# A change to a kernel

A Trainium2 kernel in raw Bass. Each change is traced through the code before it is run; then its result is given, and at the end why.

## The inputs

From the reference program:

~~~python
D_MODEL = 1024
BATCH = 1
SEQ = 256
DEPTH = 2
N_BRANCH = 4
A_HEADS = 4
A_HEAD_DIM = 128
A_WIDTH = A_HEADS * A_HEAD_DIM
IDX_HEADS = 4
IDX_DIM = 64
TOPK_MAX = 256
CB_WIDTH = 512
CB_CONV = 31
CC_WIDTH = 512
CC_CONV = 3
SB_HEADS = 4
SB_HEAD_DIM = 128
SB_WIDTH = SB_HEADS * SB_HEAD_DIM
D_FF = 2816
FFN_CONV = 3
ROPE_THETA = 500000.0
ROT_FRACTION_DIV = 4
BLOCK_Q = 128
NORM_EPS = 1e-6
SPLIT_SIZES = (A_WIDTH, A_WIDTH, A_WIDTH, IDX_HEADS * IDX_DIM, IDX_DIM, IDX_HEADS,
               2 * CB_WIDTH, 3 * CC_WIDTH, 3 * SB_WIDTH, N_BRANCH * D_MODEL)
N_IN = sum(SPLIT_SIZES)
RMS_EPS = 1e-6
Q_BLOCK = 128
MLA_HEADS = 4
MLA_NOPE = 64
MLA_ROPE = 32
MLA_V = 64
MLA_Q_LORA = 256
MLA_KV_LORA = 128
MLA_WIDTH = MLA_HEADS * MLA_V
ROPE_THETA_2 = 10000.0
GDN_HEADS = 4
GDN_DK = 128
GDN_DV = 128
GDN_CONV = 4
GDN_CHUNK = 64
GDN_WIDTH = GDN_HEADS * GDN_DV
MOBA_HEADS = 4
MOBA_DH = 64
MOBA_BLOCK = 256
MOBA_TOPK = 3
MOBA_WIDTH = MOBA_HEADS * MOBA_DH
T5_BUCKETS = 32
def setup_inputs(seed=0):
    out = dict(first_inputs(seed))
    for name, value in second_inputs(seed + 1).items():
        if name != "x":
            out[name + "_2"] = value
    return out
def setup_inputs(seed=0):
    import zlib
    import numpy as np
    out = dict(_drawn_inputs(seed))
    spreads = {}
    factors = {'g_qa': 6.894,
     'g_ka': 6.419,
     'cb_ln_b': 5.441,
     'norm_w_2': 8.0,
     'mla_q_norm_2': 8.0,
     'mla_w_uq_2': 2.901,
     'mla_kv_norm_2': 8.0,
     'gdn_norm_w_2': 8.0,
     't5_table_2': 4.911,
     'final_norm_w_2': 2.782}
    for name, (base, spread) in spreads.items():
        noise = np.random.default_rng([zlib.crc32(name.encode()), seed]).standard_normal(out[name].shape)
        drawn = base * np.exp(spread * noise) if base else spread * noise
        out[name] = __import__('jax').numpy.asarray(drawn.astype(out[name].dtype))
    for name, factor in factors.items():
        out[name] = (out[name] * factor).astype(out[name].dtype)
    return out
~~~

## The kernel

This version passes the check below. Parts that the changes do not touch are left out, as marked.

~~~python
from contextlib import ExitStack
import numpy as np
import concourse.bass as bass
from concourse import mybir
F32 = mybir.dt.float32
I32 = mybir.dt.int32
ALU = mybir.AluOpType
ACT = mybir.ActivationFunctionType
AX = mybir.AxisListType
P = 128
S = 256
D = 1024
L = 2
# ... lines 14 to 17 left out
NSLOT = 3
PART = 2 * 512
NPART = 4
# ... lines 21 to 30 left out
NPL = _at
ROWS = {"g_q": (0, 128), "g_k": (128, 128), "g_ki": (256, 64)}
CN = {}
# ... lines 34 to 38 left out
    CN[_n] = (_at, _w)
    _at += _w
NCN = _at
class Pairs(list):
    pass
class Queue:
    def __init__(self, sem):
        self.sem, self.n, self.ops, self.seen = sem, 0, [], {}
    def wait(self, *tokens):
        for t in tokens:
            if t is None:
                continue
            if isinstance(t, list):
                self.wait(*t)
            elif self.seen.get(id(t[0]), 0) < t[1]:
                self.seen[id(t[0])] = t[1]
                self.ops.append(lambda e, t=t: e.wait_ge(t[0], t[1]))
    def quiet(self, fn):
        self.ops.append(fn)
    def __call__(self, fn, *after):
        self.wait(*after)
        self.n += 1
        self.ops.append(lambda e: fn(e).then_inc(self.sem, 1))
        return (self.sem, self.n)
# ... lines 63 to 65 left out
def build(nc, a, out):
    ctx = ExitStack()
    with ctx:
        def sb(name, shape, dt=F32):
            return ctx.enter_context(nc.sbuf_tensor(name, shape, dt))
        def sem(name):
            return ctx.enter_context(nc.semaphore(name))
# ... lines 73 to 76 left out
        hhi = sb("hhi", [P, 8, S], F32R)
        hlo = sb("hlo", [P, 8, S], F32R)
        cst = sb("cst", [P, NCN])
        par = sb("par", [P, L * NPL])
        onesb = sb("onesb", [P, 128])
        mhalf = sb("mhalf", [P, 1])
        posi = sb("posi", [P, 2], I32)
        posf = sb("posf", [P, 2])
        x = sb("x", [P, 2, D])
        xn = sb("xn", [P, 2, D])
        st = sb("st", [P, 512])
        cs = sb("cs", [P, 2, 48])
        sgb = sb("sgb", [P, 4, S])
        tab = sb("tab", [32, 4])
# ... lines 91 to 98 left out
        def part1(o, n):
            assert o + n <= 18568
            return w1[:, o:o + n]
        def c4(ap):
            return ap.rearrange("p (c s) -> p c s", s=S)
        A1, B1, vAf = part1(0, 1024), part1(1024, 1024), part1(2048, 1024)
# ... lines 105 to 110 left out
        lk0 = c4(part1(8584, 1024))
        lk1 = part1(9608, 512).rearrange("p (h s) -> p h s", s=P)
        glup = part1(10120, 1144).rearrange("p (c s) -> p c s", c=4)
        cacc = c4(part1(11264, 1024))
        ccp = part1(12288, 1032).rearrange("p (c s) -> p c s", c=4)
        gbS, yc = c4(part1(13320, 1024)), c4(part1(14344, 1024))
        rt = part1(14344, 192).rearrange("p (t n) -> p t n", t=2)
# ... lines 118 to 120 left out
        def part2(o, n):
            return w2[:, o:o + n]
        big = part2(0, 8192)
        bufA, bufB, bufC, bufD, bufE, bufF, bufG, bufH, bufI, bufJ = (
            part2(8192 + 1024 * i, 1024) for i in range(10))
# ... lines 126 to 128 left out
        gdp = part2(8192 + 9216, 1036).rearrange("p (r c s) -> p r c s", r=2, c=2)
        wuq = bufD[:, 0:768].rearrange("p (k n) -> p k n", k=2)
        wukv = bufC[:, 0:512]
        gs = xn[:, :, 736:992].rearrange("p t (a d) -> p t a d", a=2)
        halves = lambda b: [b[:, 0:512], b[:, 512:1024]]
        pe, ve, ac, po = (Queue(sem(n)) for n in ("s_pe", "s_dve", "s_act", "s_pool"))
# ... lines 135 to 142 stand in the diff
        def prm(name, layer, a0=0, a1=None):
            o, w = PL[name]
            o += layer * NPL
            return par[:, o + a0:o + (w if a1 is None else a1)]
# ... lines 147 to 149 left out
        def dma(q, dst, src, s, *after):
            q.wait(*after)
            q.quiet(lambda e: e.dma_start(dst, src).then_inc(s, 16))
        ident = con("ident")
# ... lines 154 to 181 left out
                def down(i):
                    for k in range(4 * i, min(4 * i + 4, 22), 2):
                        load(w[:, k:k + 2, :], [(0, 2, 0, 512), (0, 2, 512, 1024)])
# ... lines 185 to 200 left out
        load_list()
        last_part = [max(j for j, p_ in enumerate(parts) if p_[0] == i) for i in range(len(loads))]
        used = [0]
# ... lines 204 to 209 stand in the diff
                dma(sp, ring[:, i % NSLOT, 0:k * n].rearrange("p (k n) -> p k n", k=k), src,
                    s_slot[i % NSLOT], *after)
        def split_part(j):
            i, k0, k1, c0, c1 = parts[j]
            _, k, n = loads[i]
            src = ring[:, i % NSLOT, 0:k * n].rearrange("p (k n) -> p k n", k=k)[:, k0:k1, c0:c1]
            size = (k1 - k0) * (c1 - c0)
# ... lines 217 to 223 stand in the diff
                issue(i + NSLOT, [low_made[j_] for j_, p_ in enumerate(parts[:j + 1]) if p_[0] == i])
        def take():
            j = used[0]
            used[0] += 1
            while cutq[0] <= min(j + NPART - 1, len(parts) - 1) and cutq[0] - NPART < j:
                split_part(cutq[0])
                cutq[0] += 1
            return (j,) + landed.pop(j)
        def done(j, th, tl):
            hi_done[j], lo_done[j] = th, tl
            while cutq[0] <= min(j + NPART, len(parts) - 1):
                split_part(cutq[0])
                cutq[0] += 1
        free = [None] * 8
        turn = {"m": 0, "s": 0}
        def bank(kind):
            b = turn[kind] % 4 + (4 if kind == "s" else 0)
            turn[kind] += 1
            return b, banks[b], free[b]
        def group(o, pairs, *after, start=True, stop=True, tr=False):
            pe.wait(*after)
            tok = None
            for i, (l_, r_) in enumerate(pairs):
                last = i == len(pairs) - 1
                f = (lambda e, l_=l_, r_=r_, i=i, last=last:
                     e.matmul(o, l_, r_, start=start and i == 0, stop=stop and last))
                if last:
                    tok = pe(f)
                else:
                    pe.quiet(f)
            return tok
        def turnover(o, i_, *after):
            k = i_.shape[0]
            return pe(lambda e: e.transpose(o, i_, ident[0:k, 0:k]), *after)
        def vtt(o, i0, i1, op, *after, q=None):
            return (q or ve)(lambda e: e.tensor_tensor(o, i0, i1, op), *after)
        def vts(o, i0, s1, s2, o1, o2, *after, q=None):
            if s2 is None:
                return (q or ve)(lambda e: e.tensor_scalar(o, i0, s1, None, o1), *after)
            return (q or ve)(lambda e: e.tensor_scalar(o, i0, s1, s2, o1, o2), *after)
        def vst(o, i0, s_, i1, o1, o2, *after, q=None):
            return (q or ve)(lambda e: e.scalar_tensor_tensor(out=o, in0=i0, scalar=s_, in1=i1, op0=o1, op1=o2), *after)
        def vcp(o, i_, *after, q=None):
            return (q or ve)(lambda e: e.tensor_copy(o, i_), *after)
        def act(o, i_, f, *after, **kw):
            return ac(lambda e: e.activation(o, i_, f, **kw), *after)
        def half(n):
            return mhalf[:, :].to_broadcast([P, n])
        def bc(ap, shape, ax=1):
            return ap.unsqueeze(ax).to_broadcast(shape)
# ... lines 274 to 276 left out
        def streamed(nparts, src, t_src, chans=None, toks=None, held=None, k0=0, first_=True, final=True,
# ... lines 278 to 282 left out
            for q_ in range(nparts):
                j, wh, wl, th, tl = take()
                kn = wh.shape[1]
                if q_ == 0:
                    pe.wait([h_[2] for h_ in held])
                pe.wait([t_src[c] for c in range(k0 // 2, (k0 + kn + 1) // 2)] if isinstance(t_src, Pairs)
                        else t_src)
                ends = []
                for half_, tok in ((0, th), (1, tl)):
                    pe.wait(tok)
# ... lines 293 to 314 left out
                done(j, ends[0], ends[1])
                k0 += kn
# ... lines 317 to 368 stand in the diff
                cols = slice(512 * nh, 512 * nh + 512)
                q_ = 2 * tb + nh
                ts.append(act(xn[:, tb, cols], x[:, tb, cols], ACT.Square, t_x[q_], scale=1.0 / 32,
                              accum_out=st[:, q_:q_ + 1]))
# ... lines 373 to 375 left out
            for nh in range(2):
                cols = slice(512 * nh, 512 * nh + 512)
                tn[nh, 0] = vts(xn[:, 0, cols], x[:, 0, cols], st[:, 6:7], None, ALU.mult, None, t)
                tn[nh, 1] = act(xn[:, 1, cols], x[:, 1, cols], ACT.Copy, t, scale=st[:, 7:8])
            outs = Pairs()
            for c in range(0, 8, 2):
                b, bk, fr = bank("m")
# ... lines 383 to 389 stand in the diff
                for j in range(2):
                    g = prm(gname, layer, c + j, c + j + 1)
                    tl = vst(hlo[:, c + j], bk[:, j * S:j * S + S], g, hhi[:, c + j],
# ... lines 393 to 396 left out
        def rope(v, nh, half, cos, sin, tmp, t):
            x1, x2 = v[:, :, 0:half], v[:, :, half:2 * half]
            c, s_ = bc(cos, [P, nh, half]), bc(sin, [P, nh, half])
            ts = [vtt(tmp[:, 0], x1, c, ALU.mult, t), vtt(tmp[:, 1], x2, s_, ALU.mult, t),
                  vtt(tmp[:, 2], x2, c, ALU.mult, t), vtt(tmp[:, 3], x1, s_, ALU.mult, t)]
            vtt(x1, tmp[:, 0], tmp[:, 1], ALU.subtract, ts)
            return vtt(x2, tmp[:, 2], tmp[:, 3], ALU.add, ts)
        war_pt = [None, None]
        def attend(lg, qT, kT, V, t_in, t_v, scale, mask, t_mask, outp, so, rowtiles=False, pause=0):
# ... lines 406 to 447 left out
            for tb in range(2):
                b, bk, fr = bank("s")
                t = outp(tb, bk, lambda h, kb: (V(h, kb), pt[tb][kb][:, h, :]), tb + 1,
                         [tp[tb], t_v, fr])
# ... lines 452 to 459 stand in the diff
                    next(ahead[0])
                except StopIteration:
                    ahead.pop(0)
            for _ in range(again):
                if rest:
# ... lines 465 to 468 left out
                    except StopIteration:
                        pass
# ... lines 471 to 476 stand in the diff
            sides = ([], [])
            hh = (hhi, hlo)
            qk = [A1.rearrange("p (h d) -> p h d", h=8), B1.rearrange("p (h d) -> p h d", h=8)]
# ... lines 480 to 483 left out
            rl = mer1[:, 0:4, :]
            lgs = [A1, B1]
# ... lines 486 to 491 stand in the diff
                          res.get("sgb"))
                free[b] = tsg
            held, t = streamed(4, hh, t_h, chans=4, on=go)
# ... lines 495 to 500 left out
            def conv_branch():
# ... lines 502 to 507 left out
                for j in range(31):
                    for c in range(4):
# ... lines 510 to 522 left out
                        else:
                            last[c] = vst(cacc[:, c], glup[:, c, j:j + S], wv, cacc[:, c], ALU.mult, ALU.add,
                                          last[c])
                    if j % 6 != 5:
# ... lines 527 to 545 stand in the diff
                yield
# ... lines 547 to 554 stand in the diff
                ts = [act(sq[:, c], cacc[:, c], ACT.Sigmoid, t, scale=prm("ln_g", l, c, c + 1),
                          bias=prm("ln_b", l, c, c + 1)) for c in range(4)]
                tz = [vts(cacc[:, c], cacc[:, c], prm("ln_g", l, c, c + 1), prm("ln_b", l, c, c + 1),
# ... lines 558 to 568 left out
            def indexer():
                tr_ = []
                for tb in range(2):
                    kx = ibuf[:, tb, 256:320]
                    s0 = 16 + 2 * tb
                    t = act(mk[:, tb, 0:64], kx, ACT.Square, ti[tb], accum_out=st[:, s0:s0 + 1])
                    t = vts(st[:, s0:s0 + 1], st[:, s0:s0 + 1], 1.0 / 64, 1e-6, ALU.mult, ALU.add, t)
                    t = vtt(st[:, s0 + 1:s0 + 2], st[:, s0:s0 + 1], half(1), ALU.pow, t, q=po)
# ... lines 577 to 583 stand in the diff
                for tb in range(2):
                    for hh, n in ((0, 4), (4, 1)):
# ... lines 586 to 637 left out
            def sparse():
                trs = []
                for tb in range(2):
# ... lines 641 to 646 left out
                    t = vtt(st[:, s0 + 8:s0 + 16], st[:, s0:s0 + 8], half(8), ALU.pow, t, q=po)
                    t = vtt(v, v, bc(st[:, s0 + 8:s0 + 16], [P, 8, P], 2), ALU.mult, t)
                    yield
# ... lines 650 to 656 stand in the diff
                for tb in range(2):
                    for hh in (0, 4):
# ... lines 659 to 825 left out
            drain(sides)
            t_x = row_out((hhi, hlo), mprev, t_x)
            t_h = normed_T(l, "g_ffn", t_x)
            z3 = ve(lambda e: e.memset(gpad[:, :, :, 0:2], 0.0), t_x)
# ... lines 830 to 835 stand in the diff
            def down(i6, kn, tf):
                t_nh = [None, None]
                for k in range(0, kn, 2):
# ... lines 839 to 844 stand in the diff
                n = 4 if i6 < 5 else 2
                held, t = streamed(4, hh, t_h, chans=n)
# ... lines 847 to 862 left out
                t1 = act(sg[:, 0:n], y[:, 0:n], ACT.Sigmoid, ty[0:n])
                t1 = vtt(y[:, 0:n], y[:, 0:n], sg[:, 0:n], ALU.mult, t1)
                tf = Pairs()
                for p_, (b, bk, _) in enumerate(held):
                    y2 = y[:, 2 * p_:2 * p_ + 2]
                    free[b] = vtt(y2, y2, bk[:, :].rearrange("p (c s) -> p c s", c=2), ALU.mult, t1, t)
# ... lines 869 to 894 stand in the diff
            dma(ac, bufA[:, 0:128], a["flip"], s_fl)
            for h in range(4):
# ... lines 897 to 903 left out
        def block2(l, t_x):
# ... lines 905 to 1021 left out
                return outp
            zs = big[:, 4 * S:8 * S].rearrange("p (h s) -> p h s", s=S)
            qc = big[:, 8 * S:12 * S].rearrange("p (h s) -> p h s", s=S)
# ... lines 1025 to 1035 stand in the diff
                nst[0] += n
                return st[:, o:o + n]
            beta = cell(8).rearrange("p (t h) -> p t h", t=2)
            gv = cell(8).rearrange("p (t h) -> p t h", t=2)
            gc = cell(8).rearrange("p (t h) -> p t h", t=2)
# ... lines 1041 to 1047 left out
            r3 = cell(8).rearrange("p (t h) -> p t h", t=2)
            cw = cell(8).rearrange("p (t h) -> p t h", t=2)
            ckk = cell(8).rearrange("p (t h) -> p t h", t=2)
            ea = cell(4)
            t4a = cell(8).rearrange("p (t h) -> p t h", t=2)
# ... lines 1053 to 1058 stand in the diff
                t1 = act(t4b, t4b, ACT.Exp, t1, scale=-1.0)
                t1 = act(t4b, t4b, ACT.Ln, t1, bias=1.0)
                t2 = act(ea, prm("alog", l), ACT.Exp)
                t1 = vst(t4a, t4a, 0.0, t4b, ALU.max, ALU.add, t1, t2)
                t1 = vst(gv, t4a, -1.0, bc(ea, [P, 2, 4]), ALU.mult, ALU.mult, t1, t)
# ... lines 1064 to 1079 left out
                yield
            sides[0].append(decay_prep())
            nz = [0]
# ... lines 1083 to 1109 stand in the diff
            Dm = bufH[:, :].rearrange("p (t n) -> p t n", t=2)
            LT = bufI[:, :].rearrange("p (t n) -> p t n", t=2)
            AT = bufJ[:, :].rearrange("p (t n) -> p t n", t=2)
            qg = vc
            TT, Mm = halves(part2(23040, 1024)), halves(bufH)
            T_ = halves(big[:, 4 * S:8 * S])
            BT = halves(yT[:, 2:6].rearrange("p c s -> p (c s)"))
            WT = kc
            U = qc
# ... lines 1119 to 1161 stand in the diff
                    for h in range(4):
                        t = turnover(bk[:, h * P:h * P + P], vc[:, h, tb * P:tb * P + P], fr, res["vc"])
                    v3 = bk[:, :].rearrange("p (h d) -> p h d", h=4)
                    tc = vtt(vb[:, tb].rearrange("p (h d) -> p h d", h=4), v3, bc(beta[:, tb], [P, 4, P], 2),
                             ALU.mult, t)
                    free[b] = tc
# ... lines 1168 to 1208 stand in the diff
                    res["L", tb] = vtt(l3, l3, bc(con("strict"), [P, 4, P]), ALU.mult, tt)
                    yield
                cur = {}
                for lv in range(6):
                    tB = [vtt(BT[tb].rearrange("p (h d) -> p h d", h=4),
                              LT[:, tb].rearrange("p (h d) -> p h d", h=4),
                              bc(con("lv", lv * P, lv * P + P), [P, 4, P]), ALU.mult,
                              res["L", tb], cur.get(("m", tb)), q=po if lv else ve) for tb in range(2)]
                    if lv == 0:
                        id4 = bc(ident, [P, 4, P])
# ... lines 1219 to 1225 stand in the diff
                            free[b] = cur["T", tb]
                            cur["TT", tb] = vtt(TT[tb].rearrange("p (h d) -> p h d", h=4), id4,
                                                BT[tb].rearrange("p (h d) -> p h d", h=4), ALU.subtract, tB[tb])
# ... lines 1229 to 1314 left out
                sq = LT.rearrange("p t n -> p (t n)").rearrange("p (h s) -> p h s", s=S)
                t = act(sq, o4, ACT.Square, to)
                yield
                b, bk, fr = bank("s")
                for tb in range(2):
# ... lines 1320 to 1337 stand in the diff
                    free[b] = t1
                    while "zs" not in res:
# ... lines 1340 to 1375 left out
            ve.wait(res["T_free"])
# ... lines 1377 to 1391 left out
            def rest_of(c):
                if c in (1, 2) and tfin[c] is None:
                    drain(sides)
# ... lines 1395 to 1397 left out
        def both(hv, hg, t_h, go):
            pe.wait([h_[2] for h_ in hv + hg], list(t_h))
            k0 = 0
            for q_ in range(4):
                j, wh, wl, th, tl = take()
                ends = []
                for half_, tok in ((0, th), (1, tl)):
                    pe.wait(tok)
# ... lines 1406 to 1422 left out
                                    pe.quiet(f)
                done(j, ends[0], ends[1])
# ... lines 1425 to 1431 stand in the diff
            t_x = block1(l, t_x)
        for l in range(L):
            t_x = block2(l, t_x)
# ... lines 1435 to 1438 left out
        for tb in range(2):
            t2 = vst(xn[:, tb], x[:, tb], st[:, 4 + tb:5 + tb], fnw, ALU.mult, ALU.mult, t, (s_fn, 16))
            dma(sp, out[0, tb * P:tb * P + P, :], xn[:, tb], s_out, t2)
        sp.wait((s_out, 32))
        sp.wait((s_sc, 16))
# ... lines 1444 to 1493 left out
    ang = np.arange(S, dtype=np.float32)[:, None] * inv2[None, :]
    cc, ss = np.cos(ang.astype(np.float32)), np.sin(ang.astype(np.float32))
    put("rope2", np.concatenate([cc[:P], ss[:P], cc[P:], ss[P:]], 1))
    return c, oh, np.ascontiguousarray(np.eye(P, dtype=np.float32)[::-1])
# ... lines 1498 to 1534 left out
    scratch = nc.dram_tensor("toeplitz", (4, 512), F32, kind="Internal")
# ... lines 1536 to 1541 left out
~~~

## The check

Each version is built for the chip and then run in the instruction-level simulator with its race detector on. The run must end, and the outputs must be finite and agree with the reference within bounds. A version can fail by a data race, a semaphore race, a deadlock, NaN or inf, wrong values, a read of memory that it has not written, or a refusal by the build. The simulator fills memory that was never written with NaN and refuses most reads of bytes that still belong to an earlier tile. The race detector takes semaphore waits and drains, with what follows from them, as order. Queue order serves between TensorE's matmuls and transposes, except in the row-tile case below; on another engine it does not order a compute instruction's write after an earlier compute instruction's read, whatever the distance. It also counts as data races, when nothing orders them, two engines on one PSUM bank and 32-partition quadrant, reads included; two matmuls from different row tiles of one tiling mode into one bank and quadrant; and two Pool instructions in which different Q7 cores both read or both write the same 16 partitions, the cores being counted from each operand's start partition. A wait on an engine's compute instruction covers its earlier compute instructions. Most reads of SBUF or PSUM bytes last written under another tensor's name are refused, padding included.

## Change 1, to the kernel above

~~~diff
--- before.py
+++ after.py
@@ -135,8 +135,8 @@
         sp = Queue(sem("s_sp"))
         s_slot = [sem(f"s_slot{i}") for i in range(NSLOT)]
         s_gn, s_fl = sem("s_gn"), sem("s_fl")
-        s_c, s_p, s_x, s_pos, s_tab, s_sc, s_bi, s_u, s_out, s_fn = (
-            sem(n) for n in ("s_c", "s_p", "s_x", "s_pos", "s_tab", "s_sc", "s_bi", "s_u", "s_out", "s_fn"))
+        s_c, s_p, s_x, s_pos, s_tab, s_sc, s_bi, s_u, s_out, s_fn, s_id = (
+            sem(n) for n in ("s_c", "s_p", "s_x", "s_pos", "s_tab", "s_sc", "s_bi", "s_u", "s_out", "s_fn", "s_id"))
         def con(name, a0=0, a1=None):
             o, w = CN[name]
             return cst[:, o + a0:o + (w if a1 is None else a1)]
@@ -204,6 +204,7 @@
         cutq = [0]
         landed = {}
         hi_done, lo_done, low_made = {}, {}, {}
+        calm = [False]
         def issue(i, *after):
             if i < len(loads):
                 src, k, n = loads[i]
@@ -217,7 +218,7 @@
             h_, l_ = (w_[:, j % NPART, 0:size].rearrange("p (k n) -> p k n", k=k1 - k0) for w_ in (whi, wlo))
             th = act(h_, src, ACT.Copy, (s_slot[i % NSLOT], 16 * (i // NSLOT + 1)), hi_done.get(j - NPART),
                      low_made.get(j - NPART))
-            tl = vtt(l_, src, h_, ALU.subtract, th, lo_done.get(j - NPART), q=po if j % 3 == 1 else ve)
+            tl = vtt(l_, src, h_, ALU.subtract, th, lo_done.get(j - NPART), q=po if calm[0] or j % 3 == 1 else ve)
             landed[j] = (h_, l_, th, tl)
             low_made[j] = tl
             if j == last_part[i]:
@@ -317,52 +318,24 @@
                 if on:
                     on()
             return held, ends[1]
+        assert CN["ident"] == (0, 128)
         dma(sp, x[:, :, :], a["x"][0].rearrange("(t p) d -> p t d", p=P), s_x)
-        dma(sp, cst[:, :], a["consts"], s_c)
-        dma(sp, par[:, :], a["params"], s_p)
+        dma(sp, cst[:, 0:128], a["consts"][:, 0:128], s_id)
         for i in range(NSLOT):
+            if i == 1:
+                dma(sp, par[:, :], a["params"], s_p)
             issue(i)
+        dma(sp, cst[:, 128:NCN], a["consts"][:, 128:NCN], s_c)
         dma(ac, posi[:, :], a["pos"], s_pos)
         dma(ac, tab[:, :], a["t5_table_2"], s_tab)
         dma(ac, A1[0:32, 0:512], a["onehot"], s_tab)
         dma(ac, gains, a["gains"], s_gn)
         GAIN = (s_gn, 16)
-        CST, PAR, XIN = (s_c, 16), (s_p, 16), (s_x, 16)
+        CST, PAR, XIN, IDN = (s_c, 16), (s_p, 16), (s_x, 16), (s_id, 16)
         t_ones = ve(lambda e: e.memset(onesb[:, :], 1.0))
         t_mh = ve(lambda e: e.memset(mhalf[:, :], -0.5))
         z1 = ve(lambda e: e.memset(glup[:, :, 0:30], 0.0))
         z2 = ve(lambda e: e.memset(ccp[:, :, 0:2], 0.0))
-        t = vcp(posf[:, :], posi[:, :], (s_pos, 16))
-        tt_ = None
-        ang, kk, ki, r_ = rt[:, :, 0:24], rt[:, :, 24:48], rt[:, :, 48:72], rt[:, :, 72:96]
-        tw = []
-        for tb in range(2):
-            tw.append(vts(ang[:, tb], con("invf"), posf[:, tb:tb + 1], None, ALU.mult, None, t, CST))
-        MAGIC = 12582912.0
-        TWO = [6.28125, 0.0019350051879882812, 3.019916050561733e-07, 2.0561020951390433e-14]
-        assert abs(sum(TWO) - 2 * np.pi) < 1e-12
-        for which in range(2):
-            o = cs[:, :, 24 * which:24 * which + 24]
-            t = vts(kk, ang, float(1 / (2 * np.pi)), 0.25 if which == 0 else 0.0, ALU.mult, ALU.add, tw, t)
-            t = vts(kk, kk, MAGIC, -MAGIC, ALU.add, ALU.add, t)
-            t = vts(ki, kk, 1 / 4096.0, MAGIC, ALU.mult, ALU.add, t)
-            t = vts(ki, ki, -MAGIC, 4096.0, ALU.add, ALU.mult, t)
-            t = vtt(kk, kk, ki, ALU.subtract, t)
-            src = ang
-            for c in TWO:
-                t = vst(r_, ki, -c, src, ALU.mult, ALU.add, t)
-                t = vst(r_, kk, -c, r_, ALU.mult, ALU.add, t)
-                src = r_
-            if which == 0:
-                t = vts(r_, r_, float(np.pi / 2), None, ALU.add, None, t)
-            t = vts(r_, r_, 3.1415925, -3.1415925, ALU.min, ALU.max, t)
-            t = act(o, r_, ACT.Sin, t)
-        t_cs = t
-        b, bk, _ = bank("s")
-        t = group(bk[0:4, 0:512], [(tab[:, :], A1[0:32, 0:512])], (s_tab, 32))
-        t = vcp(part1(13320, 512)[0:4], bk[0:4, :], t)
-        free[b] = t
-        dma(ac, a["scratch"], part1(13320, 512)[0:4], s_sc, t)
         def normed_T(layer, gname, t_x):
             ts = []
             for tb, nh in ((0, 0), (1, 0), (0, 1), (1, 1)):
@@ -383,7 +356,7 @@
                 for j in range(2):
                     for tb in range(2):
                         tk = turnover(bk[:, j * S + tb * P:j * S + tb * P + P],
-                                      xn[:, tb, (c + j) * P:(c + j + 1) * P], tn[c // 4, tb], fr, CST)
+                                      xn[:, tb, (c + j) * P:(c + j + 1) * P], tn[c // 4, tb], fr, IDN)
                 for j in range(2):
                     g = prm(gname, layer, c + j, c + j + 1)
                     th = act(hhi[:, c + j], bk[:, j * S:j * S + S], ACT.Copy, tk, PAR, scale=g)
@@ -452,8 +425,14 @@
                 war_pt[tb] = t[0]
                 free[b] = t[1]
             yield
+        urgent = []
         def tick(sides):
             ahead, rest = sides
+            if urgent:
+                try:
+                    next(urgent[0])
+                except StopIteration:
+                    urgent.pop(0)
             again = 1 if ahead else 2
             if ahead:
                 try:
@@ -471,6 +450,42 @@
         def drain(sides):
             while sides[0] or sides[1]:
                 tick(sides)
+        def tables(res):
+            t = vcp(posf[:, :], posi[:, :], (s_pos, 16))
+            ang, kk, ki, r_ = rt[:, :, 0:24], rt[:, :, 24:48], rt[:, :, 48:72], rt[:, :, 72:96]
+            tw = []
+            for tb in range(2):
+                tw.append(vts(ang[:, tb], con("invf"), posf[:, tb:tb + 1], None, ALU.mult, None, t, CST))
+            MAGIC = 12582912.0
+            TWO = [6.28125, 0.0019350051879882812, 3.019916050561733e-07, 2.0561020951390433e-14]
+            assert abs(sum(TWO) - 2 * np.pi) < 1e-12
+            for which in range(2):
+                o = cs[:, :, 24 * which:24 * which + 24]
+                t = vts(kk, ang, float(1 / (2 * np.pi)), 0.25 if which == 0 else 0.0, ALU.mult, ALU.add, tw, t)
+                t = vts(kk, kk, MAGIC, -MAGIC, ALU.add, ALU.add, t)
+                t = vts(ki, kk, 1 / 4096.0, MAGIC, ALU.mult, ALU.add, t)
+                t = vts(ki, ki, -MAGIC, 4096.0, ALU.add, ALU.mult, t)
+                t = vtt(kk, kk, ki, ALU.subtract, t)
+                yield
+                src = ang
+                for c in TWO:
+                    t = vst(r_, ki, -c, src, ALU.mult, ALU.add, t)
+                    t = vst(r_, kk, -c, r_, ALU.mult, ALU.add, t)
+                    src = r_
+                if which == 0:
+                    t = vts(r_, r_, float(np.pi / 2), None, ALU.add, None, t)
+                t = vts(r_, r_, 3.1415925, -3.1415925, ALU.min, ALU.max, t)
+                yield
+                t = act(o, r_, ACT.Sin, t)
+            res["cs"] = t
+            yield
+            b, bk, _ = bank("s")
+            t = group(bk[0:4, 0:512], [(tab[:, :], A1[0:32, 0:512])], (s_tab, 32))
+            t = vcp(part1(13320, 512)[0:4], bk[0:4, :], t)
+            free[b] = t
+            yield
+            dma(ac, a["scratch"], part1(13320, 512)[0:4], s_sc, t)
+        at_start = {}
         def block1(l, t_x):
             t_h = normed_T(l, "g_mix", t_x)
             res = {}
@@ -486,6 +501,8 @@
             F = [(fhi[:, r], flo[:, r]) for r in range(2)]
             def go():
                 tick(sides)
+            if l == 0:
+                sides[0].append(tables(at_start))
             held, t = streamed(4, hh, t_h, chans=4, on=go)
             for p_, (b, bk, _) in enumerate(held):
                 tsg = act(sgb[:, 2 * p_:2 * p_ + 2].rearrange("p c s -> p (c s)"), bk[:, :], ACT.Sigmoid, t,
@@ -527,19 +544,22 @@
                         yield
                 add_tap(*made)
                 yield
+                t = vtt(lk0[:, 0:2], cacc[:, 0:2], cacc[:, 2:4], ALU.add, last)
+                t = vtt(lk0[:, 0], lk0[:, 0], lk0[:, 1], ALU.add, t)
                 yield
                 b, bk, fr = bank("s")
-                t = group(bk[:, 0:S], [(onesb[:, :], cacc[:, c]) for c in range(4)], last, fr, t_ones)
+                t = group(bk[:, 0:S], [(onesb[:, :], lk0[:, 0])], t, fr, t_ones)
                 t = vst(cacc, bc(bk[:, 0:S], [P, 4, S]), -1.0 / 512, cacc, ALU.mult, ALU.add, t)
                 free[b] = t
                 sq = lk0
                 t = act(sq, cacc, ACT.Square, t)
+                t = vtt(sq[:, 0:2], sq[:, 0:2], sq[:, 2:4], ALU.add, t, q=po)
+                t = vtt(sq[:, 0], sq[:, 0], sq[:, 1], ALU.add, t, q=po)
                 yield
                 yield
                 b, bk, fr = bank("s")
                 for tb in range(2):
-                    t1 = group(bk[:, tb:tb + 1], [(sq[:, c, tb * P:tb * P + P], onesb[:, 0:1]) for c in range(4)],
-                               t, fr)
+                    t1 = group(bk[:, tb:tb + 1], [(sq[:, 0, tb * P:tb * P + P], onesb[:, 0:1])], t, fr)
                 t = vts(st[:, 12:14], bk[:, 0:2], 1.0 / 512, 1e-6, ALU.mult, ALU.add, t1)
                 free[b] = t
                 t = vtt(st[:, 14:16], st[:, 12:14], half(2), ALU.pow, t, q=po)
@@ -547,8 +567,7 @@
                 yield
                 b, bk, fr = bank("s")
                 for tb in range(2):
-                    t1 = group(bk[:, tb * P:tb * P + P], [(st[:, 14 + tb:15 + tb].to_broadcast([P, P]), ident)],
-                               t, fr)
+                    t1 = turnover(bk[:, tb * P:tb * P + P], st[:, 14 + tb:15 + tb].to_broadcast([P, P]), t, fr)
                 t = vtt(cacc, cacc, bc(bk[:, 0:S], [P, 4, S]), ALU.mult, t1)
                 free[b] = t
                 yield
@@ -577,7 +596,7 @@
                     t = vst(kx, kx, st[:, s0 + 1:s0 + 2], row("g_ki", l), ALU.mult, ALU.mult, t, GAIN)
                     v = ibuf[:, tb, 0:320].rearrange("p (h d) -> p h d", h=5)
                     tmp = mk[:, tb, 0:160].rearrange("p (a h d) -> p a h d", a=4, h=5)
-                    tr_.append(rope(v, 5, 8, cs[:, tb, 16:24], cs[:, tb, 40:48], tmp, [t, t_cs]))
+                    tr_.append(rope(v, 5, 8, cs[:, tb, 16:24], cs[:, tb, 40:48], tmp, [t, at_start["cs"]]))
                 for _ in range(4):
                     yield
                 te = []
@@ -650,7 +669,7 @@
                     vtt(v[:, 0:4], v[:, 0:4], bc(row("g_q", l), [P, 4, P]), ALU.mult, t, GAIN)
                     t = vtt(v[:, 4:8], v[:, 4:8], bc(row("g_k", l), [P, 4, P]), ALU.mult, t, GAIN)
                     tmp = sq.rearrange("p h d -> p (h d)")[:, 0:512].rearrange("p (a h d) -> p a h d", a=4, h=8)
-                    trs.append(rope(v, 8, 16, cs[:, tb, 0:16], cs[:, tb, 24:40], tmp, [t, t_cs]))
+                    trs.append(rope(v, 8, 16, cs[:, tb, 0:16], cs[:, tb, 24:40], tmp, [t, at_start["cs"]]))
                     yield
                 te = []
                 yield
@@ -830,6 +849,7 @@
             acc = [bank("s") for _ in range(4)]
             fre = [None, None]
             pend = None
+            t_xo = [None] * 4
             y = A1.rearrange("p (c s) -> p c s", c=4)
             sg = B1.rearrange("p (c s) -> p c s", c=4)
             lastg = [z3, z3]
@@ -839,6 +859,8 @@
                     for nh in range(2):
                         _, t_nh[nh] = streamed(1, F[i6 % 2], tf, toks=512, held=[acc[nh], acc[2 + nh]], k0=k,
                                          first_=i6 == 0 and k == 0, final=i6 == 5 and k == kn - 2)
+                        if i6 == 5 and k == kn - 2:
+                            add_half(acc, nh, t_nh[nh], t_xo)
                 fre[i6 % 2] = t_nh[1]
                 return t_nh
             for i6 in range(6):
@@ -869,26 +891,31 @@
                     fh, fl = F[i6 % 2]
                     tf.append(split(fh[:, 2 * p_:2 * p_ + 2], fl[:, 2 * p_:2 * p_ + 2], y2, free[b], fre[i6 % 2]))
                 if pend:
+                    calm[0] = i6 == 5
                     down(*pend)
                 pend = (i6, n, tf)
-            return row_add(acc, down(*pend))
-        def row_add(acc, t_nh):
-            t_x = [None] * 4
-            for tb, nh in ((0, 0), (1, 0), (0, 1), (1, 1)):
+            down(*pend)
+            calm[0] = False
+            return t_xo
+        def add_half(acc, nh, t, t_xo):
+            for tb in range(2):
                 b, bk = acc[2 * tb + nh][0:2]
                 xs = x[:, tb, nh * 512:nh * 512 + 512]
-                free[b] = t_x[2 * tb + nh] = vtt(xs, bk[:, :], xs, ALU.add, t_nh[nh])
-            return t_x
+                free[b] = t_xo[2 * tb + nh] = vtt(xs, bk[:, :], xs, ALU.add, t)
         def row_out(src, t_src, t_x, order=(0, 1, 2, 3), before=None, on=None):
             acc = [bank("m") for _ in range(4)]
-            t_nh = [None, None]
+            t_xo = [None] * 4
             for n, c in enumerate(order):
                 if before:
                     before(c)
+                calm[0] = n > 1
                 for nh in range(2):
-                    _, t_nh[nh] = streamed(1, src, t_src[c], toks=512, held=[acc[nh], acc[2 + nh]], k0=2 * c,
+                    _, t = streamed(1, src, t_src[c], toks=512, held=[acc[nh], acc[2 + nh]], k0=2 * c,
                                     first_=n == 0, final=n == 3, on=on)
-            return row_add(acc, t_nh)
+                    if n == 3:
+                        add_half(acc, nh, t, t_xo)
+            calm[0] = False
+            return t_xo
         def bias_tiles(t_x):
             for h in range(4):
                 dma(ac, big[:, h * S:(h + 1) * S], a["toep"][h], s_bi, (s_sc, 16), t_x)
@@ -1025,11 +1052,18 @@
             kc = big[:, 12 * S:16 * S].rearrange("p (h s) -> p h s", s=S)
             vc = big[:, 16 * S:20 * S].rearrange("p (h s) -> p h s", s=S)
             bg = st[:, 128:144].rearrange("p (t n) -> p t n", t=2)
-            held, t = streamed(1, hh, t_h, toks=8)
-            tbg = []
-            for tb, (b, bk, _) in enumerate(held):
-                free[b] = vcp(bg[:, tb], bk[:, 0:8], t)
-                tbg.append(free[b])
+            (b, bk, fr) = bank("m")
+            pe.wait(fr, list(t_h))
+            j, wh, wl, th, tl = take()
+            ends = []
+            for half_, tok in ((0, th), (1, tl)):
+                pe.wait(tok)
+                prs = [((wh, wl)[half_][:, k, :], s_[:, k, :]) for k in range(8)
+                       for s_ in ((hhi, hlo) if half_ == 0 else (hhi,))]
+                ends.append(group(bk[0:8, 0:S], prs, start=half_ == 0, stop=half_ == 1))
+            done(j, *ends)
+            rows8 = part2(23040, S)[0:8]
+            free[b] = t_rows = act(rows8, bk[0:8, 0:S], ACT.Copy, ends[1])
             nst = [160]
             def cell(n):
                 o = nst[0]
@@ -1053,6 +1087,10 @@
             t4b = cell(8).rearrange("p (t h) -> p t h", t=2)
             assert nst[0] <= 512
             def decay_prep():
+                b, bk, fr = bank("s")
+                for tb in range(2):
+                    t = turnover(bk[:, 8 * tb:8 * tb + 8], rows8[:, tb * P:tb * P + P], t_rows, fr)
+                free[b] = tbg = vcp(bg, bk[:, 0:16].rearrange("p (t n) -> p t n", t=2), t)
                 t = act(beta, bg[:, :, 0:4], ACT.Sigmoid, tbg)
                 ta = vtt(t4a, bg[:, :, 4:8], bc(prm("dtb", l), [P, 2, 4]), ALU.add, tbg)
                 t1 = act(t4b, t4a, ACT.Abs, ta)
@@ -1083,27 +1121,41 @@
             lastg = [None, None]
             def conv4(dst, ci, tag):
                 held, t = streamed(4, hh, t_h, chans=4, on=go)
+                te = []
                 for p_, (b, bk, _) in enumerate(held):
-                    r = p_
-                    free[b] = t1 = act(gdp[:, r, :, 3:259], bk[:, :].rearrange("p (c s) -> p c s", c=2), ACT.Copy,
-                                       t, lastg[r], z4)
-                    tj = [t1, t1]
-                    for k4 in range(4):
-                        for j in range(2):
-                            c = 2 * p_ + j
-                            wv = prm("gdn_w", l, (ci + c) * 4 + k4, (ci + c) * 4 + k4 + 1)
-                            if k4 == 0:
-                                tj[j] = vts(dst[:, c], gdp[:, r, j, 0:S], wv, None, ALU.mult, None, tj[j])
-                            else:
-                                tj[j] = vst(dst[:, c], gdp[:, r, j, k4:k4 + S], wv, dst[:, c],
-                                            ALU.mult, ALU.add, tj[j])
-                    lastg[r] = list(tj)
-                    tmp = bufI[:, p_ * 512:p_ * 512 + 512]
-                    d2 = dst[:, 2 * p_:2 * p_ + 2].rearrange("p c s -> p (c s)")
-                    t1 = act(tmp, d2, ACT.Sigmoid, tj, res.get("silu"))
-                    t1 = vtt(d2, d2, tmp, ALU.mult, t1)
-                    res["silu"] = t1
+                    free[b] = t1 = act(gdp[:, p_, :, 3:259], bk[:, :].rearrange("p (c s) -> p c s", c=2), ACT.Copy,
+                                       t, lastg[p_], z4)
+                    te.append(t1)
+                war = res.get("silu")
+                def taps():
+                    tj = [None] * 4
+                    for p_ in range(2):
+                        for k4 in range(4):
+                            for j in range(2):
+                                c = 2 * p_ + j
+                                wv = prm("gdn_w", l, (ci + c) * 4 + k4, (ci + c) * 4 + k4 + 1)
+                                if k4 == 0:
+                                    tj[c] = vts(dst[:, c], gdp[:, p_, j, 0:S], wv, None, ALU.mult, None, te[p_])
+                                else:
+                                    tj[c] = vst(dst[:, c], gdp[:, p_, j, k4:k4 + S], wv, dst[:, c],
+                                                ALU.mult, ALU.add, tj[c])
+                        lastg[p_] = tj[2 * p_:2 * p_ + 2]
+                        if p_ == 0:
+                            yield
+                    tm_ = []
+                    for p_ in range(2):
+                        d2 = dst[:, 2 * p_:2 * p_ + 2].rearrange("p c s -> p (c s)")
+                        tmp = bufI[:, p_ * 512:p_ * 512 + 512]
+                        t1 = act(tmp, d2, ACT.Sigmoid, tj[2 * p_:2 * p_ + 2], war)
+                        tm_.append((d2, tmp, t1))
+                    yield
+                    for d2, tmp, t1 in tm_:
+                        res["silu"] = t1 = vtt(d2, d2, tmp, ALU.mult, t1)
                     res[tag] = t1
+                    yield
+                g = taps()
+                next(g)
+                urgent.append(g)
             ktk = big[:, 20 * S:24 * S].rearrange("p (t n) -> p t n", t=2)
             ke = big[:, 24 * S:28 * S].rearrange("p (t n) -> p t n", t=2)
             vb = big[:, 28 * S:32 * S].rearrange("p (t n) -> p t n", t=2)
@@ -1119,43 +1171,43 @@
             Ut = U.rearrange("p h s -> p (h s)").rearrange("p (t n) -> p t n", t=2)
             Sst = [gs[:, h // 2, h % 2] for h in range(4)]
             def delta():
+                junk = bufH
+                def turned(src, q_, tag, after=None):
+                    out_, tn_ = [], []
+                    for tb in range(2):
+                        b, bk, fr = bank("s")
+                        for h in range(4):
+                            t = turnover(bk[:, h * P:h * P + P], src[:, h, tb * P:tb * P + P], fr, res[tag])
+                        tn_ += [act(junk[:, (4 * tb + h) * P:(4 * tb + h + 1) * P], bk[:, h * P:h * P + P],
+                                    ACT.Square, t, after, accum_out=ss[:, q_, tb, h:h + 1]) for h in range(4)]
+                        free[b] = tn_[-4:]
+                        out_.append((b, bk))
+                    t = vts(ss[:, q_], ss[:, q_], 1e-6, None, ALU.add, None, tn_)
+                    return out_, vtt(rs[:, q_].rearrange("p t h -> p (t h)"), ss[:, q_].rearrange("p t h -> p (t h)"),
+                                     half(8), ALU.pow, t, q=po)
+                while "kc" not in res:
+                    yield
+                kb_, tk_ = turned(kc, 0, "kc")
+                yield
+                yield
+                t1 = vtt(r1, rs[:, 0], beta, ALU.mult, tk_, res["dec"])
+                t4 = vst(cw, r1, -1.0, egc, ALU.mult, ALU.mult, t1)
+                t5 = vtt(ckk, rs[:, 0], edl, ALU.mult, tk_)
+                for tb, (b, bk) in enumerate(kb_):
+                    v3 = bk[:, :].rearrange("p (h d) -> p h d", h=4)
+                    vtt(ktk[:, tb].rearrange("p (h d) -> p h d", h=4), v3, bc(cw[:, tb], [P, 4, P], 2),
+                        ALU.mult, t4)
+                    free[b] = vtt(ke[:, tb].rearrange("p (h d) -> p h d", h=4), v3, bc(ckk[:, tb], [P, 4, P], 2),
+                                  ALU.mult, t5)
+                yield
                 while "qc" not in res:
                     yield
-                sqk, sqq = bufH, part2(23040, 1024)
-                t1 = act(sqk, kc.rearrange("p h s -> p (h s)"), ACT.Square,
-                         res["kc"], res["silu"])
-                t2 = act(sqq, qc.rearrange("p h s -> p (h s)"), ACT.Square, res["qc"])
-                yield
-                yield
-                b, bk, fr = bank("s")
-                for q_, src in ((0, sqk), (1, sqq)):
-                    sv_ = src.rearrange("p (h s) -> p h s", s=S)
-                    for tb in range(2):
-                        for h in range(4):
-                            c = q_ * 8 + tb * 4 + h
-                            t = group(bk[:, c:c + 1], [(sv_[:, h, tb * P:tb * P + P], onesb[:, 0:1])], t1, t2, fr)
-                t = vts(ss.rearrange("p q t h -> p (q t h)"), bk[:, 0:16], 1e-6, None, ALU.add, None, t)
-                free[b] = t
-                t = vtt(rs.rearrange("p q t h -> p (q t h)"), ss.rearrange("p q t h -> p (q t h)"),
-                        half(16), ALU.pow, t, q=po)
-                tq_ = vts(rs[:, 1], rs[:, 1], float(P) ** -0.5, None, ALU.mult, None, t)
-                t1 = vtt(r1, rs[:, 0], beta, ALU.mult, t, res["dec"])
-                t3 = vtt(r3, rs[:, 1], egc, ALU.mult, tq_)
-                t4 = vst(cw, r1, -1.0, egc, ALU.mult, ALU.mult, t1)
-                t5 = vtt(ckk, rs[:, 0], edl, ALU.mult, t)
-                yield
+                _, tq_ = turned(qc, 1, "qc", tk_)
+                yield
+                tq_ = vts(rs[:, 1], rs[:, 1], float(P) ** -0.5, None, ALU.mult, None, tq_)
+                tqq = vtt(r3, rs[:, 1], rs[:, 1], ALU.mult, tq_)
                 tt3 = []
                 for tb in range(2):
-                    b, bk, fr = bank("s")
-                    for h in range(4):
-                        t = turnover(bk[:, h * P:h * P + P], kc[:, h, tb * P:tb * P + P], fr, res["kc"])
-                    v3 = bk[:, :].rearrange("p (h d) -> p h d", h=4)
-                    ta = vtt(ktk[:, tb].rearrange("p (h d) -> p h d", h=4), v3, bc(cw[:, tb], [P, 4, P], 2),
-                             ALU.mult, t, t4)
-                    tb_2 = vtt(ke[:, tb].rearrange("p (h d) -> p h d", h=4), v3, bc(ckk[:, tb], [P, 4, P], 2),
-                               ALU.mult, t, t5)
-                    free[b] = tb_2
-                    yield
                     while "vc" not in res:
                         yield
                     b, bk, fr = bank("s")
@@ -1168,41 +1220,34 @@
                     tt3.append(tc)
                     yield
                 for tb in range(2):
-                    pr_ = []
-                    for vec, mat, dst in ((gv, con("tri"), 0), (r1, ident, 1), (rs[:, 1], ident, 2), (r3, ident, 3)):
-                        b, bk, fr = bank("s")
-                        for h in range(4):
-                            t = group(bk[:, h * P:h * P + P], [(vec[:, tb, h:h + 1].to_broadcast([P, P]), mat)],
-                                      t1, t3, tq_, fr)
-                        if dst == 0:
-                            for h in range(4):
-                                tt = vts(Dm[:, tb, h * P:h * P + P], bk[:, h * P:h * P + P], ngc[:, tb, h:h + 1], 0.0,
-                                         ALU.add, ALU.min, t)
-                            free[b] = tt
-                            tt = act(Dm[:, tb], Dm[:, tb], ACT.Exp, tt)
-                            td = vtt(Dm[:, tb].rearrange("p (h d) -> p h d", h=4),
-                                     Dm[:, tb].rearrange("p (h d) -> p h d", h=4),
-                                     bc(con("tri"), [P, 4, P]), ALU.mult, tt)
-                        elif dst == 1:
-                            tD1 = vtt(LT[:, tb], Dm[:, tb], bk[:, :], ALU.mult, t, td)
-                            free[b] = tD1
-                        elif dst == 2:
-                            tD2 = vtt(AT[:, tb], Dm[:, tb], bk[:, :], ALU.mult, t)
-                            free[b] = tD2
-                        else:
-                            tqg = vtt(qg[:, :, tb * P:tb * P + P], qc[:, :, tb * P:tb * P + P],
-                                      bk[:, :].rearrange("p (h d) -> p h d", h=4), ALU.mult, t, tt3)
-                            free[b] = tqg
-                    yield
-                    for src, dst in ((kc, LT), (qc, AT)):
+                    q4 = lambda v: v.rearrange("p (h d) -> p h d", h=4)
+                    b, bk, fr = bank("s")
+                    for h in range(4):
+                        t = turnover(bk[:, h * P:h * P + P], gc[:, tb, h:h + 1].to_broadcast([P, P]), fr, tq_)
+                    te_ = act(AT[:, tb], bk[:, :], ACT.Exp, t)
+                    for h in range(4):
+                        tt = vts(Dm[:, tb, h * P:h * P + P], bk[:, h * P:h * P + P], ngc[:, tb, h:h + 1], 0.0,
+                                 ALU.add, ALU.min, t)
+                    free[b] = [tt, te_]
+                    tt = act(Dm[:, tb], Dm[:, tb], ACT.Exp, tt)
+                    tqg = vtt(qg[:, :, tb * P:tb * P + P], qc[:, :, tb * P:tb * P + P], q4(AT[:, tb]), ALU.mult,
+                              te_, tt3)
+                    b, bk, fr = bank("s")
+                    for h in range(4):
+                        t = turnover(bk[:, h * P:h * P + P], r1[:, tb, h:h + 1].to_broadcast([P, P]), fr, t1)
+                    yield
+                    td = vtt(q4(Dm[:, tb]), q4(Dm[:, tb]), bc(con("tri"), [P, 4, P]), ALU.mult, tt)
+                    free[b] = tD1 = vtt(LT[:, tb], Dm[:, tb], bk[:, :], ALU.mult, t, td)
+                    yield
+                    for src, dst, dec in ((kc, LT, LT), (qc, AT, Dm)):
                         b, bk, fr = bank("s")
                         for h in range(4):
                             t = group(bk[:, h * P:h * P + P],
                                       [(kc[:, h, tb * P:tb * P + P], src[:, h, tb * P:tb * P + P])], fr)
                         for h in range(4):
                             sl = slice(h * P, h * P + P)
-                            tt = vst(dst[:, tb, sl], bk[:, sl], rs[:, 0, tb, h:h + 1], dst[:, tb, sl],
-                                     ALU.mult, ALU.mult, t, tD1, tD2)
+                            tt = vst(dst[:, tb, sl], bk[:, sl], rs[:, 0, tb, h:h + 1], dec[:, tb, sl],
+                                     ALU.mult, ALU.mult, t, tD1, tqg)
                         free[b] = tt
                     res["A", tb] = tt
                     l3 = LT[:, tb].rearrange("p (h d) -> p h d", h=4)
@@ -1219,7 +1264,7 @@
                         for tb in range(2):
                             b, bk, fr = bank("s")
                             for h in range(4):
-                                t = group(bk[:, h * P:h * P + P], [(BT[tb][:, h * P:h * P + P], ident)], tB[tb], fr)
+                                t = turnover(bk[:, h * P:h * P + P], BT[tb][:, h * P:h * P + P], tB[tb], fr)
                             cur["m", tb] = t
                             cur["T", tb] = vtt(T_[tb].rearrange("p (h d) -> p h d", h=4), id4,
                                                bk[:, :].rearrange("p (h d) -> p h d", h=4), ALU.subtract, t)
@@ -1320,18 +1365,20 @@
                     for h in range(4):
                         t1 = group(bk[:, tb * 4 + h:tb * 4 + h + 1],
                                    [(sq[:, h, tb * P:tb * P + P], onesb[:, 0:1])], t, fr)
-                t = vts(ss[:, 0].rearrange("p t h -> p (t h)"), bk[:, 0:8], 1.0 / P, 1e-6, ALU.mult, ALU.add, t1)
+                t = vst(ss[:, 0].rearrange("p t h -> p (t h)"), bk[:, 0:8], 1.0 / P,
+                        r3.rearrange("p t h -> p (t h)"), ALU.mult, ALU.mult, t1, tqq)
                 free[b] = t
+                t = vts(ss[:, 0], ss[:, 0], 1e-6, None, ALU.add, None, t)
                 t = vtt(rs[:, 0].rearrange("p t h -> p (t h)"), ss[:, 0].rearrange("p t h -> p (t h)"), half(8),
                         ALU.pow, t, q=po)
+                t = vtt(rs[:, 0], rs[:, 0], rs[:, 1], ALU.mult, t)
                 yield
                 for p_ in range(2):
                     b, bk, fr = bank("s")
                     for j in range(2):
                         for tb in range(2):
-                            t1 = group(bk[:, j * S + tb * P:j * S + tb * P + P],
-                                       [(rs[:, 0, tb, 2 * p_ + j:2 * p_ + j + 1].to_broadcast([P, P]), ident)],
-                                       t, fr)
+                            t1 = turnover(bk[:, j * S + tb * P:j * S + tb * P + P],
+                                          rs[:, 0, tb, 2 * p_ + j:2 * p_ + j + 1].to_broadcast([P, P]), t, fr)
                     y2 = o4[:, 2 * p_:2 * p_ + 2]
                     t1 = vst(y2, y2, prm("gdn_n", l), bk[:, :].rearrange("p (c s) -> p c s", c=2),
                              ALU.mult, ALU.mult, t1, to)
@@ -1425,7 +1472,6 @@
                 k0 += 2
                 go()
             return ends[1], None
-        t_m5 = t_mh
         fnw = mer[:, 0:4].rearrange("p c s -> p (c s)")
         t_x = [XIN] * 4
         for l in range(L):
~~~

### Trace

1. The diff, hunk by hunk:
- Semaphore `s_id` and flag `calm` are added. `calm[0]` sends the low-part subtract to Pool.
- `cst` arrives in two DMAs, on `s_id` and `s_c`. `par` is issued after `issue(0)`. The rotary and T5 tables leave the start of the program.
- `normed_T` transposes wait `IDN`.
- `urgent` is a new list served by `tick`. `tables` is a generator that uses `rt`, `cs`, one "s" bank, `A1`, `part1(13320,512)` and `s_sc`.
- Conv branch: sums over `lk0` and a `turnover` broadcast. `t_cs` becomes `at_start["cs"]`.
- `add_half` replaces `row_add`.
- Block 2 beta/decay projection: 8 rows in `rows8`, transposed in `decay_prep`.
- `conv4`: taps are deferred into `urgent`.
- `delta`: `turned` with `junk = bufH`; the decay broadcast, `AT`, `Dm`, `qg` and the norm are reworked.

2. Do the constants arrive before use? `cst[:, 0:128]` carries `s_id` +16 and `IDN` is 16, with `CN["ident"] == (0, 128)` asserted. The remainder carries `s_c` +16, and `vts(ang..., CST)` puts that wait on the Vector queue at the first tick. PE readers of `tri` come much later, behind Vector tokens. `par` keeps its own semaphore and `PAR` is waited in `normed_T`. Nothing unordered is seen.

3. `tables`, run by hand. Each tick resumes `ahead[0]` once. Resumes 1 and 2 cover `which=0`, 3 and 4 cover `which=1`, 5 issues the second Sin and sets `res["cs"]`, 6 issues the matmul and copy, and 7 issues the scratch DMA. The first `streamed(4, ...)` gives four ticks. `bank("s")` is taken without waiting `free`; if fewer than four "s" banks were handed out earlier, that entry is None. The writers of `A1`, `gbS` and `yc` are in left-out lines, so their order against resumes 6 and 7 stays open.

4. Conv branch sums. `lk0[:, 0:2]` is written by `vtt(..., last)`, then `lk0[:, 0]` waits `t`, then the group waits `t`. The ACT square into `sq` = `lk0` comes after `vst`, which waited that group's token, so the PE read is over. Both Pool adds wait their predecessor. This is a closed chain.

5. `add_half`. With `i6 == 5 and k == kn - 2`, kn=2 gives k=0: `final` is true for nh 0, then nh 1. Each half's two banks (`acc[nh]`, `acc[2+nh]`) are read after that half's own last token, and the other half's matmuls use other banks. No bank is shared there.

6. Block 2 rows. `bk[0:8, 0:S]` comes from lhsT [128, 8] and rhs [128, 256], legal shapes. ACT copies to `rows8` after `ends[1]`. In `decay_prep`, `turnover` uses `ident[0:8, 0:8]` and waits `t_rows`. `vcp(bg, ...)` reads 16 columns after the last transpose. `decay_prep` starts only at a tick, after `t_rows` exists.

7. `conv4` taps. `next(g)` issues p_=0 and sets `lastg[0]`. The next stream's tick 1 does p_=1, sets `lastg[1]` and issues both sigmoids; tick 2 sets `res["silu"]` and `res[tag]`; tick 3 pops. The next evacuation follows tick 4, so `lastg` and `war` are fresh. `delta` spins on `"kc"` and `"qc"`, and `tick` serves `urgent` first, so the spin ends.

8. `turned`. ACT squares eight blocks into `junk` and accumulates into `ss`; the second call waits `tk_`, a Pool token behind all of the first call's squares. For kc, `free[b] = tn_[-4:]` is set, then two yields pass before Vector reads `bk` into `ktk` and `ke`. Could another generator take the same bank meanwhile? It would wait only for the ACT reads. That needs three "s" turns within two ticks. `attend` takes two in its final step, but the block 2 generators are in left-out lines, so this is possible and not shown.

9. Decay broadcast, tb=0. Four `turnover` calls fill one bank, columns 0 to 511, all 128 partitions, last token `t`. Then:
 `te_ = act(AT[:, tb], bk[:, :], ACT.Exp, t)`
 `tt = vts(Dm[:, tb, ...], bk[:, ...], ngc..., 0.0, ALU.add, ALU.min, t)` four times.
ACT and Vector both read `bk` and both wait only PE's `t`. Is there another edge? `te_` is waited by Vector first in `tqg = vtt(..., te_, tt3)`, issued after the four `vts`. ACT waits `tt` only in the next ACT instruction, the `Exp` on `Dm`. `free[b] = [tt, te_]` protects only the next user of the bank. Neither read is ordered against the other.

10. Might an earlier Vector wait cover `te_`? A token for `te_` exists only once it is issued, and the `vts` calls wait just `t`. Both engines are released by the same PE completion, so they may overlap. The Trainium skill's PSUM page says ScalarE read with VectorE read on one bank and quadrant raises a collision, with wrong data in the readers. The check counts this as a data race.

11. The removed form had only Vector reading this bank (`dst == 0`), so the conflict is new. It recurs for tb=1 and for each layer. `kc` in step 8 is not such a pair: Vector's reads come after `tk_`, which follows the ACT reads.

12. Remaining places. `AT` is `bufJ`, over `gdp`; the PE queue waited `res["vc"]` before the gc transposes, so the taps are over when `te_` writes. `LT` is `bufI`; `tqg` waited `tt3`, behind `res["vc"]`, before `tD1` writes. The matmul products use `dec` = `Dm` for `AT` and wait `tqg`, which has read `AT`. The norm algebra with r3 = rs², then the extra `rs[:, 1]`, equals scaling q late. The writes are ordered.

13. Ranking. Certain on every schedule: ACT and Vector reading one PSUM bank, all quadrants, released by the same token in `delta`. Possible only: the early-freed kc bank of step 8, also a race. The likely failure is a bank conflict reported in block 2, layer 0.

Verdict before the run: it fails with a data race (chance of passing: 4 in 100).

### Result

The version failed with a data race.

~~~text
PsumBankConflict: PSUM bank conflict (core 0): DVE READ(bank5) and the earlier Activation READ(bank5) both use PSUM bank 5, partitions 0-31, and nothing orders them: the earlier instruction is Activation instruction #811 and engine DVE is only synchronized with Activation instructions through #810.
Prior Instruction I-3444 : ACT Activation wait:S[s_pe]>=1043 out=[dt.float32@w2_set+17408:[[24064, 128], [1, 512]]] in=[dt.float32@bank5_set:[[512, 128], [1, 512]], 0, 1, 0] func=ActivationFunctionType.Exp  update:S[s_act]++1
Current Instruction I-6248 : DVE TensorScalarPtr wait:S[s_pe]>=1043 out=[dt.float32@w2_set+15360:[[24064, 128], [1, 128]]] in=[dt.float32@bank5_set:[[512, 128], [1, 128]], dt.float32@st_set+184:[[512, 128], [1, 1]], 0] op0=AluOpType.add reverse0=False op1=AluOpType.min reverse1=False apply_transpose=False is_tensor_scalar_addr=False is_scalar_tensor_tensor=False is_tensor_tensor_scan=False negate_second_output=False  update:S[s_dve]++1
~~~

## Trying a fix

Steps 9 and 10 found it: Activation #811 is `te_`, reading bank5 into w2_set+17408 (`AT`); the DVE read writes w2_set+15360 (`Dm`). Both wait only s_pe>=1043, and DVE is synchronized through #810. The four `vts` need `te_`, which already follows `t`.

~~~diff
--- before.py
+++ after.py
@@ -1228,5 +1228,5 @@
                     for h in range(4):
                         tt = vts(Dm[:, tb, h * P:h * P + P], bk[:, h * P:h * P + P], ngc[:, tb, h:h + 1], 0.0,
-                                 ALU.add, ALU.min, t)
+                                 ALU.add, ALU.min, te_)
                     free[b] = [tt, te_]
                     tt = act(Dm[:, tb], Dm[:, tb], ACT.Exp, tt)
~~~

Vector now starts its bank reads after the ACT read, and through it after the transposes. No cycle arises: `te_` needs only PE, and the `Exp` on `Dm` comes later in the ACT queue. No space or bank turn changes. The early-freed kc bank of step 8 was passed in the run before this message, so it probably holds. Faults in the later norm or in layer 1, unreached so far, are the main risk. Chance of passing: 77 in 100.

The patched version passed the check.

The pass confirms that ordering the Vector reads behind `te_` removes the reported conflict; this version was not run on a chip. The patch cures the fault and gives up the overlap of the two reads; `te_` in `free[b]` is now redundant but harmless. The forecast's kc-bank remark rests on left-out lines; the patch leaves that release list as it was.

## Why change 1 failed

The deciding rule is that two engines may not access one PSUM bank and 32-partition quadrant unordered, reads included. The check states it, and the Trainium skill's PSUM page agrees. Before the change `egc` entered `r3`, whose broadcast had its own bank, and only Vector read these banks.

A chip would be exposed too: the page measures ScalarE read against VectorE read as raising `PSUM_COLLISION`, with mostly wrong data when they overlap. This kernel on a chip: not run.

The trace in hindsight. The trace's forecast was right. Step 9 decided it by listing both readers of the bank and their waits, and step 10 excluded an earlier cover. Step 12's placing of `AT` in `bufJ` also holds: 8192 + 9216 is the printed offset. Step 8's doubt, that `free[b] = tn_[-4:]` omits Vector's later reads of the kc banks, rested on generators in left-out lines. The patched version leaves those lines unchanged and passed, so no conflict was reported there in that run. Step 3's question about writers of `A1`, `gbS` and `yc` also rested on left-out lines; the patched version does not touch it, and its run reported nothing.

To carry over. When a change lets two engines access one PSUM bank and 32-partition quadrant, reads included, check that a wait, direct or through other waits, orders one access after the other; a shared wait on the matmul or transpose before them orders neither against the other.
